# A two-layer mixer trunk with feed-forward blocks, planned onto five engines

A Trainium2 kernel in Tile, and a series of changes to it. Each change is traced through the code, then its result is given.

The kernel runs a delta-rule and attention mixer, a gated mixer and two feed-forward blocks over 256 tokens of width 2048. Every engine call is first recorded on stand-in tiles; `record` derives its `deps` from overlapping regions, and `h.group` chains the PE writes to one tile. `plan` then simulates the five engines, gives each tile a numbered place of its tag (58 for `unit`, 3 for `raw`, 6 each for `whi` and `wlo`) and returns the calls sorted by planned start. `run` issues them on real tiles with one tag for each place, so a tile's first write waits until the previous tile of that place is released. `dense` streams weights through `raw`, splits them on ACT and DVE into `hi` and `lo`, and accumulates three matmuls for each piece in PSUM.

## The inputs

The reference program's inputs, by name, type and shape:

~~~text
x: float32 [1, 256, 2048]
even_norm: float32 [1, 2048]
even_w_in: float32 [1, 2048, 5392]
even_conv: float32 [1, 4, 3072]
even_a_log: float32 [1, 8]
even_dt_bias: float32 [1, 8]
even_sinks: float32 [1, 16]
even_onorm: float32 [1, 128]
even_w_out: float32 [1, 2048, 2048]
odd_norm: float32 [1, 2048]
odd_w_in: float32 [1, 2048, 4096]
odd_ln_g: float32 [1, 2048]
odd_ln_b: float32 [1, 2048]
odd_w_s: float32 [1, 8, 128, 128]
odd_b_s: float32 [1, 8, 128]
odd_w_out: float32 [1, 2048, 2048]
ffn_norm: float32 [2, 2048]
ffn_w_gate: float32 [2, 2048, 5632]
ffn_w_up: float32 [2, 2048, 5632]
ffn_w_down: float32 [2, 5632, 2048]
final_norm: float32 [2048]
~~~

## The kernel

This version passes the check below.

~~~python
from collections import deque
from contextlib import ExitStack, contextmanager
import numpy as np
import concourse.bass as bass
import concourse.tile as tile
from concourse import mybir
F32 = mybir.dt.float32
F32R = mybir.dt.float32r
BF16 = mybir.dt.bfloat16
AF = mybir.ActivationFunctionType
ALU = mybir.AluOpType
AX = mybir.AxisListType
P = 128
D = 2048
SEQ = 256
NT = SEQ // P
KB = 4
CW = 512
NCH = D // CW
DFF = 5632
EPS = 1e-6
NEG = -1e30
A_Q, A_KV, B_W = 1024, 128, 1024
B_H, B_DH = 8, 128
OFF_KA = A_Q
OFF_Q = A_Q + 2 * A_KV
OFF_K = OFF_Q + B_W
OFF_V = OFF_K + B_W
OFF_Z = OFF_V + B_W
OFF_BETA = OFF_Z + B_W
EVEN_IN = OFF_BETA + 2 * B_H
EVEN_CHUNKS = [
    ("kvg", [(OFF_KA, OFF_Q), (OFF_BETA, EVEN_IN)]),
    ("qa0", [(0, 512)]),
    ("k0", [(OFF_K, OFF_K + 512)]),
    ("q0", [(OFF_Q, OFF_Q + 512)]),
    ("v0", [(OFF_V, OFF_V + 512)]),
    ("qa1", [(512, 1024)]),
    ("k1", [(OFF_K + 512, OFF_K + 1024)]),
    ("q1", [(OFF_Q + 512, OFF_Q + 1024)]),
    ("v1", [(OFF_V + 512, OFF_V + 1024)]),
    ("z0", [(OFF_Z, OFF_Z + 512)]),
    ("z1", [(OFF_Z + 512, OFF_Z + 1024)]),
]
PLAIN_CHUNKS = [[(n * CW, (n + 1) * CW)] for n in range(NCH)]
ODD_CHUNKS = [[(D + n * CW, D + (n + 1) * CW)] for n in range(NCH)] + PLAIN_CHUNKS
NFF = DFF // CW
FF_CHUNKS = [[(n * CW, (n + 1) * CW)] for n in range(NFF)]
def chunk_width(cols):
    return sum(b - a for a, b in cols)
C_TRI, C_TB, C_SU, C_H0, C_DMASK, C_ONE, C_AM, C_LVL, C_UP, C_SAME, C_DIAG = 0, 1, 2, 3, 4, 5, 6, 8, 10, 11, 12
NCONST = 16
SB = 16
class Op:
    __slots__ = ("call", "engine", "cost", "prio", "n", "table", "deps", "users", "missing", "avail", "start", "end",
                 "tiles", "nbytes")
class Held:
    __slots__ = ("tag", "writes", "reads", "left", "taken", "first", "last", "like", "place", "real", "group")
class Schedule:
    ENGINES = ("pe", "act", "dve", "pool", "sp")
    TABLES = {AF.Silu: "silu", AF.Gelu: "gelu", AF.Exp: "exp", AF.Ln: "ln"}
    def __init__(self, slots):
        self.ops, self.tiles, self.touched = [], {}, []
        self.slots = slots
        self.prio = 5
    def tile(self, t, tag):
        h = Held()
        h.like, h.place, h.real, h.group = t, None, None, []
        h.tag, h.writes, h.reads, h.left, h.taken, h.first, h.last = tag, [], [], 0, 0, None, None
        self.tiles[t.tensor.name] = h
        return t
    @staticmethod
    def region(ap):
        step, parts = ap.ap[0]
        p0, lo = divmod(ap.offset, step) if step else (0, ap.offset)
        return p0, p0 + parts, lo, lo + 1 + sum(st * (n - 1) for st, n in ap.ap[1:])
    def record(self, engine, f, args, kw, cost, table=None, nbytes=0):
        aps = [a for a in (*args, *kw.values()) if isinstance(a, bass.AP)]
        nout = 1 + ("accum_out" in kw)
        if nout == 2:
            aps = [aps[0], kw["accum_out"]] + [a for a in aps[1:] if a is not kw["accum_out"]]
        op = Op()
        op.call, op.engine, op.cost, op.prio, op.n = (f, args, kw), engine, cost, self.prio, len(self.ops)
        op.table, op.nbytes, op.users, op.avail, op.end = table, nbytes, [], 0.0, None
        deps, tiles = set(), {}
        for i, ap in enumerate(aps):
            h = self.tiles.get(ap.tensor.name)
            if h is None:
                continue
            if h.first is None:
                h.first = op.n
                self.touched.append(h)
            h.last = op.n
            if ap.tensor.name not in tiles:
                tiles[ap.tensor.name] = h
                h.left += 1
            a, b, c, d = self.region(ap)
            hit = lambda r: r[0] < b and a < r[1] and r[2] < d and c < r[3]
            deps.update(w for r, w in h.writes if hit(r))
            if i < nout:
                if engine == "pe":
                    deps.update(h.group)
                    h.group = [op]
                deps.update(w for r, w in h.reads if hit(r))
                inside = lambda r: a <= r[0] and r[1] <= b and c <= r[2] and r[3] <= d
                h.writes = [x for x in h.writes if not inside(x[0])]
                h.reads = [x for x in h.reads if not inside(x[0])]
                h.writes.append(((a, b, c, d), op))
            else:
                h.reads.append(((a, b, c, d), op))
        deps.discard(op)
        op.deps, op.tiles, op.missing = deps, list(tiles.values()), len(deps)
        for dep in deps:
            dep.users.append(op)
        self.ops.append(op)
    def run(self, ctx, tc):
        order = self.plan()
        pool = lambda name, **kw: ctx.enter_context(tc.tile_pool(name=name, bufs=1, **kw))
        pools = {True: pool("psum", space=bass.MemoryType.PSUM), False: pool("data")}
        ctx.enter_context(tc.manual_schedule())
        def real(a):
            h = self.tiles.get(a.tensor.name) if isinstance(a, bass.AP) else None
            if h is None:
                return a
            if h.real is None:
                tag = f"{h.tag}_{h.place}"
                t = h.like
                h.real = pools[t.space == bass.MemoryType.PSUM].tile(
                    list(t.shape), t.dtype, tag=tag, name=f"{tag}_{h.first}", bufs=1)
            r = bass.AP(h.real.tensor, a.offset, a.ap)
            return r if a.dtype == h.real.dtype else r.bitcast(a.dtype)
        for op in order:
            f, args, kw = op.call
            f(*map(real, args), **{k: real(a) for k, a in kw.items()})
    @staticmethod
    def hop(a, b):
        if a.nbytes:
            return 400.0 if b.engine == "act" else 0.0
        if a.engine == b.engine:
            return 127.0 if a.engine == "dve" else 0.0
        return 215.0 if b.engine == "pe" else 200.0 if a.engine == "pe" else 130.0
    def plan(self):
        import heapq
        free = dict.fromkeys(self.ENGINES, 0.0)
        waiting = {e: [] for e in free}
        ready = {e: [] for e in free}
        blocked = {tag: [] for tag in self.slots}
        room = {tag: deque(range(n)) for tag, n in self.slots.items()}
        held = {tag: np.zeros(len(self.ops) + 1, np.int32) for tag in self.slots}
        for h in self.touched:
            held[h.tag][h.first] += 1
            held[h.tag][h.last + 1] -= 1
        for v in held.values():
            np.cumsum(v, out=v)
        front = 0
        returns = []
        dma, table, done, order = 0.0, None, 0, []
        for op in self.ops:
            if not op.missing:
                heapq.heappush(waiting[op.engine], (0.0, op.n, op))
        def may_take(h):
            if not room[h.tag]:
                return False
            return h.first <= front or held[h.tag][front:h.first].max() < self.slots[h.tag]
        while done < len(self.ops):
            best = None
            for e in free:
                if ready[e]:
                    t = free[e]
                elif waiting[e]:
                    t = max(free[e], waiting[e][0][0])
                else:
                    continue
                if best is None or t < best[0]:
                    best = (t, e)
            if returns and (best is None or returns[0][0] <= best[0]):
                t, _, tag, place = heapq.heappop(returns)
                room[tag].append(place)
                for op in blocked[tag]:
                    heapq.heappush(waiting[op.engine], (max(op.avail, t), op.n, op))
                blocked[tag] = []
                continue
            assert best is not None, "no instruction can go on"
            t, e = best
            while waiting[e] and waiting[e][0][0] <= t:
                _, _, op = heapq.heappop(waiting[e])
                heapq.heappush(ready[e], (op.prio, op.n, op))
            op = heapq.heappop(ready[e])[2]
            first = [h for h in op.tiles if not h.taken]
            short = next((h for h in first if not may_take(h)), None)
            if short is not None:
                op.avail = free[e] = t
                blocked[short.tag].append(op)
                continue
            for h in first:
                h.place = room[h.tag].popleft()
                h.taken = 1
                held[h.tag][front:h.first] += 1
            cost = op.cost
            if op.table and op.table != table:
                table, cost = op.table, cost + 1283.0
            free[e] = end = t + cost
            if op.nbytes:
                dma = max(dma, t + 1600.0) + op.nbytes / 360.0
                end = dma + 1000.0
            op.start, op.end = t, end
            order.append(op)
            done += 1
            while front < len(self.ops) and self.ops[front].end is not None:
                front += 1
            for h in op.tiles:
                h.left -= 1
                h.taken = max(h.taken, end)
                if not h.left:
                    held[h.tag][front:h.last + 1] -= 1
                    heapq.heappush(returns, (h.taken + 100.0, done, h.tag, h.place))
            for u in op.users:
                u.missing -= 1
                u.avail = max(u.avail, end + self.hop(op, u))
                if not u.missing:
                    heapq.heappush(waiting[u.engine], (u.avail, u.n, u))
        order.sort(key=lambda op: op.start)
        return order
class Engine:
    def __init__(self, engine, key, schedule):
        self.engine, self.key, self.schedule = engine, key, schedule
    def __getattr__(self, name):
        f = getattr(self.engine, name)
        def record(*args, **kw):
            aps = [a for a in (*args, *kw.values()) if isinstance(a, bass.AP)]
            size = lambda a: a.free_size()
            n, k, table, nbytes = size(aps[0]), self.key, None, 0
            scalars = sum(size(a) == 1 for a in aps[1:] if a.tensor.name in self.schedule.tiles or True)
            if name == "dma_start":
                cost, nbytes = (1040.0 if k == "pool" else 60.0), 4 * P * n
            elif k == "pe":
                cost = 3.0 + (107.0 if name == "transpose" else
                              (1.0 if aps[1].dtype == F32R and n >= 256 else 4.0) * n / 2.4)
            elif k == "act":
                given = sum(not isinstance(kw.get(x, 0.0), float) for x in ("scale", "bias"))
                cost = (51.0 if aps[1].space == bass.MemoryType.PSUM else 93.0) + 0.833 * n + 93.0 * given
                if name == "activation":
                    table = self.schedule.TABLES.get(args[2])
                    cost += 93.0 * ("accum_out" in kw)
            elif k == "dve":
                n = size(aps[1]) if name in ("tensor_reduce", "bn_stats") else n
                cost = 69.0 + (0.521 if name == "tensor_scalar" else 1.042) * n + 60.0 * scalars
            else:
                cost = (165.0 if ALU.pow in args else 2.0) * n + (300.0 if n > 100 else 800.0)
            self.schedule.record(k, f, args, kw, cost, table, nbytes)
        return record
class Engines:
    pass
class Trunk:
    SLOTS = {"unit": 58, "wide": 4, "raw": 3, "whi": 6, "wlo": 6, "side": 4, "mm": 4, "yt": 2}
    SPARE = {"unit": 0, "wide": 0}
    def __init__(self, ctx, tc, t):
        self.tc, self.t = tc, t
        self.schedule = sch = Schedule({k: v - self.SPARE.get(k, 0) for k, v in self.SLOTS.items()})
        self.nc = nc = Engines()
        nc.tensor = Engine(tc.nc.tensor, "pe", sch)
        nc.scalar = Engine(tc.nc.scalar, "act", sch)
        nc.vector = Engine(tc.nc.vector, "dve", sch)
        nc.gpsimd = Engine(tc.nc.gpsimd, "pool", sch)
        nc.sync = Engine(tc.nc.sync, "sp", sch)
        nc.swdge = Engine(tc.nc.gpsimd, "pool", sch)
        pool = lambda name, **kw: ctx.enter_context(tc.tile_pool(name=name, bufs=1, **kw))
        self.sp = pool("stand_ins")
        self.pp = pool("stand_ins_psum", space=bass.MemoryType.PSUM)
        self.n = 0
    @contextmanager
    def prio(self, p):
        old, self.schedule.prio = self.schedule.prio, p
        yield
        self.schedule.prio = old
    def slot(self, shape, dtype, tag, pool=None):
        self.n += 1
        t = (pool or self.sp).tile(list(shape), dtype, tag=tag, name=f"{tag}_{self.n}", bufs=1)
        return self.schedule.tile(t, tag)
    def unit(self, dtype=F32, shape=(P, KB, P)):
        return self.slot(shape, dtype, "unit")
    def wide(self, shape):
        return self.slot(shape, F32, "wide")
    def side(self, *shape):
        return self.slot(shape, F32, "side", self.pp)
    def bank(self, w=CW):
        return self.slot((P, w), F32, "mm", self.pp)
    def keep(self, shape, name, dtype=F32):
        self.n += 1
        tag = f"{name}_{self.n}"
        self.schedule.slots[tag] = 1
        return self.slot(shape, dtype, tag)
    def small(self, shape, name):
        return self.keep(shape, name)
    def const(self, src, shape, name):
        c = self.keep(shape, name)
        self.nc.swdge.dma_start(c, src)
        return c
    def load_hidden(self, n):
        for t in range(NT):
            hx = self.keep((P, CW), "h")
            self.nc.sync.dma_start(hx, self.t["x"][t, n])
            self.h[t][n] = hx
    def load_consts(self):
        nc, t = self.nc, self.t
        self.ident = self.keep((P, P), "ident")
        nc.sync.dma_start(self.ident, t["ident"])
        self.gains = self.const(t["gains"], [P, 4, 16], "gains")
        self.junk = self.keep((P, CW), "junk", BF16)
        self.mhalf = self.keep((P, 8), "mhalf")
        nc.vector.memset(self.mhalf, -0.5)
    def load_tables(self):
        nc, t = self.nc, self.t
        self.ct = []
        for i in range(0, NCONST, 4):
            u = self.unit()
            nc.swdge.dma_start(u, t["ctab"][:, i:i + 4])
            self.ct += [u[:, k] for k in range(4)]
        self.conv = self.const(t["conv"], [P, 24, 4], "conv")
        row = t["rows"]
        rows = self.keep((P, 160), "rows")
        nc.swdge.dma_start(rows, row.partition_broadcast(P))
        self.dtb, self.alog = rows[:, 0:8], rows[:, 8:16]
        self.sinks, self.onorm = rows[:, 16:32], rows[:, 32:160]
        self.bs = self.const(t["bs"], [P, 8], "bs")
    def begin_norm(self):
        self.ss = self.small([P, NT, NCH], "ss")
        self.units = []
    def chunk_stats(self, n):
        for t in range(NT):
            junk = self.junk
            self.nc.scalar.activation(junk, self.h[t][n], AF.Square, accum_out=self.ss[:, t, n:n + 1])
    def end_norm(self):
        nc = self.nc
        tot = self.small([P, NT], "tot")
        nc.vector.tensor_reduce(tot, self.ss, AX.X, ALU.add)
        self.rstd = self.rsqrt(tot, [P, NT], 1.0 / D, EPS, "rstd")
    def rsqrt(self, x, shape, scale, eps, tag):
        nc = self.nc
        a = self.small(shape, tag + "a")
        nc.vector.tensor_scalar(a, x, scale, eps, ALU.mult, ALU.add)
        r = self.small(shape, tag)
        nc.gpsimd.tensor_tensor(r, a, self.mhalf[:, 0:shape[1]], ALU.pow)
        return r
    def new_unit(self):
        return [[self.unit(F32R), self.unit(F32R)] for _ in range(NT)]
    def split(self, src, pair):
        hi, lo = pair
        self.nc.scalar.copy(hi, src)
        self.nc.vector.tensor_tensor(lo, src, hi.bitcast(F32), ALU.subtract)
    def fill_unit(self, srcs, gain=None):
        nc = self.nc
        unit = []
        for t, src in enumerate(srcs):
            ps = self.tok_major(lambda k: src[:, k * P:(k + 1) * P])
            if gain is not None:
                tmp = self.unit()
                nc.vector.tensor_tensor(tmp, ps, gain.unsqueeze(2).to_broadcast([P, KB, P]), ALU.mult)
                ps = tmp
            unit.append([self.unit(F32R), self.unit(F32R)])
            self.split(ps, unit[t])
        return unit
    def dense(self, w, units, off, width=CW, pcs=None):
        nc = self.nc
        ps = [self.bank(width) for _ in range(NT)]
        pcs = range(len(units)) if pcs is None else pcs
        size = P * KB * width
        for unit, pc in zip(units, pcs):
            with self.prio(0):
                raw = self.slot((P, KB, width), F32, "raw")
                o = off + pc * size
                nc.sync.dma_start(raw, w[o:o + size].rearrange("(p k n) -> p k n", p=P, k=KB))
            for k in range(KB):
                with self.prio(0):
                    hi, lo = self.slot((P, width), F32R, "whi"), self.slot((P, width), F32R, "wlo")
                    nc.scalar.copy(hi, raw[:, k])
                    nc.vector.tensor_tensor(lo, raw[:, k], hi.bitcast(F32), ALU.subtract)
                with self.prio(9):
                    for t in range(NT):
                        xh, xl = unit[t]
                        st = pc == pcs[0] and k == 0
                        sp = pc == pcs[-1] and k == KB - 1
                        nc.tensor.matmul(ps[t], xh[:, k], hi, start=st, stop=False)
                        nc.tensor.matmul(ps[t], xh[:, k], lo, start=False, stop=False)
                        nc.tensor.matmul(ps[t], xl[:, k], hi, start=False, stop=sp)
        return ps
    def residual(self, n, ps):
        with self.prio(1):
            for t in range(NT):
                self.nc.vector.tensor_tensor(self.h[t][n], ps[t], self.h[t][n], ALU.add)
    def project(self, w, units, gain, pcs=None):
        self.begin_norm()
        size = D * CW if pcs is not None else len(units) * KB * P * CW
        for n in range(NCH):
            self.residual(n, self.dense(w, units, n * size, pcs=pcs))
            with self.prio(1):
                if gain is not None:
                    self.units.append(self.fill_unit([self.h[t][n] for t in range(NT)], gain[:, KB * n:KB * (n + 1)]))
                self.chunk_stats(n)
                if gain is None:
                    for t in range(NT):
                        self.nc.vector.tensor_tensor(self.h[t][n], self.h[t][n], self.gf[n], ALU.mult)
    def gate_columns(self, ps):
        ba = self.small([P, 2, NT, B_H], "ba")
        for t in range(NT):
            self.nc.scalar.activation(ba[:, :, t], ps[t][:, 256:272].rearrange("p (c h) -> p c h", c=2),
                                      AF.Identity, scale=self.rstd[:, t:t + 1])
        return ba
    def gates(self, ba):
        nc = self.nc
        k = lambda tag: self.small([P, NT, B_H], tag)
        beta, x, e, g = k("beta"), k("gx"), k("ge"), k("gg")
        nc.scalar.activation(beta, ba[:, 0], AF.Exp, scale=-1.0)
        nc.vector.tensor_scalar(beta, beta, 1.0, None, ALU.add)
        nc.vector.reciprocal(beta, beta)
        nc.vector.tensor_tensor(x, ba[:, 1], self.dtb.unsqueeze(1).to_broadcast([P, NT, B_H]), ALU.add)
        nc.scalar.activation(e, x, AF.Abs)
        nc.scalar.activation(e, e, AF.Exp, scale=-1.0)
        nc.scalar.activation(e, e, AF.Ln, bias=1.0)
        nc.vector.scalar_tensor_tensor(g, x, 0.0, e, ALU.max, ALU.add)
        ea = self.small([P, B_H], "ea")
        nc.scalar.activation(ea, self.alog, AF.Exp)
        nc.vector.tensor_scalar(ea, ea, -1.0, None, ALU.mult)
        nc.vector.tensor_tensor(g, g, ea.unsqueeze(1).to_broadcast([P, NT, B_H]), ALU.mult)
        cum = self.side(P, 4, NT, B_H)
        flat = lambda v: v.rearrange("p t h -> p (t h)")
        tri = self.ct[C_TRI]
        for i, c in enumerate((C_TRI, C_TB, C_SU, C_H0)):
            nc.tensor.matmul(flat(cum[:, i]), self.ct[c], flat(g), start=True, stop=True)
        gam, tb, tail, tail2 = k("gam"), k("tb"), self.small([P, B_H], "tail"), self.small([P, B_H], "tail2")
        nc.vector.tensor_copy(gam, cum[:, 0])
        nc.vector.tensor_copy(tb, cum[:, 1])
        nc.vector.tensor_copy(tail, cum[:, 2, 0])
        nc.vector.tensor_tensor(tail2, cum[:, 3, 1], tail, ALU.add)
        self.g, self.gam, self.tb, self.tails, self.beta = g, gam, tb, (tail, tail2), beta
    def decay(self, gr):
        nc = self.nc
        tri, dm = self.ct[C_TRI], self.ct[C_DMASK]
        dt = [self.unit() for _ in range(3)]
        tgs = []
        for t in range(NT):
            tg = self.unit()
            for h in range(4):
                nc.vector.tensor_scalar(tg[:, h], tri, self.g[:, t, 4 * gr + h:4 * gr + h + 1], None, ALU.mult)
            tgs.append(tg)
        for t, tg in enumerate(tgs):
            rep = self.side(P, 4, P)
            nc.tensor.matmul(rep.rearrange("p h i -> p (h i)"), self.ct[C_ONE],
                             tg.rearrange("p h i -> p (h i)"), start=True, stop=True)
            for h in range(4):
                hc = slice(4 * gr + h, 4 * gr + h + 1)
                nc.vector.scalar_tensor_tensor(dt[t][:, h, :64], rep[:, h, :64], self.gam[:, t, hc], dm[:, :64],
                                               ALU.subtract, ALU.add)
                nc.vector.scalar_tensor_tensor(dt[t][:, h, 64:], rep[:, h, 64:], self.tb[:, t, hc], dm[:, 64:],
                                               ALU.add, ALU.add)
                if t == 1:
                    nc.scalar.activation(dt[2][:, h, :64], rep[:, h, :64], AF.Exp, bias=self.tails[0][:, hc])
                    nc.scalar.activation(dt[2][:, h, 64:], rep[:, h, 64:], AF.Exp, bias=self.tails[1][:, hc])
            nc.scalar.activation(dt[t], dt[t], AF.Exp)
            for d, tj in ((dt[t], t),) + (((dt[2], 0),) if t == 1 else ()):
                nc.gpsimd.tensor_tensor(d, d, self.bc(self.beta[:, tj, 4 * gr:4 * gr + 4]), ALU.mult)
        return dt
    def zgate(self, ps):
        nc = self.nc
        zg = [self.unit() for _ in range(NT)]
        for t in range(NT):
            nc.scalar.activation(zg[t], ps[t].rearrange("p (h d) -> p h d", h=4), AF.Silu, scale=self.rstd[:, t:t + 1])
            nc.gpsimd.tensor_tensor(zg[t], zg[t], self.onorm.unsqueeze(1).to_broadcast([P, 4, P]), ALU.mult)
        return zg
    def tok_tile(self, ps):
        tok = [self.unit(shape=(P, CW)) for _ in range(NT)]
        for t in range(NT):
            self.nc.scalar.activation(tok[t], ps[t], AF.Identity, scale=self.rstd[:, t:t + 1])
        return tok
    def conv_silu(self, tok, cb):
        nc = self.nc
        out = [self.unit() for _ in range(NT)]
        for b in range(0, 4, 2):
            ch = self.side(P, 2, SEQ)
            for i in range(2):
                for t in range(NT):
                    nc.tensor.transpose(ch[:, i, t * P:(t + 1) * P], tok[t][:, (b + i) * P:(b + i + 1) * P],
                                        self.ident)
            y = self.unit(shape=(P, 2, SEQ))
            for i in range(2):
                w = self.conv[:, cb + b + i]
                nc.scalar.activation(y[:, i], ch[:, i], AF.Identity, scale=w[:, 3:4])
            for i in range(2):
                w = self.conv[:, cb + b + i]
                for s in range(1, 4):
                    nc.vector.scalar_tensor_tensor(y[:, i, s:], ch[:, i, :SEQ - s], w[:, 3 - s:4 - s], y[:, i, s:],
                                                   ALU.mult, ALU.add)
            for t in range(NT):
                nc.scalar.activation(out[t][:, b:b + 2], y[:, :, t * P:(t + 1) * P], AF.Silu)
        return out
    def tok_major(self, src):
        ps = self.side(P, 4, P)
        for h in range(4):
            self.nc.tensor.transpose(ps[:, h], src(h), self.ident)
        return ps
    def sumsq(self, ps, tag):
        ss = self.small([P, 4], tag)
        for h in range(4):
            junk = self.junk
            self.nc.scalar.activation(junk[:, :P], ps[:, h], AF.Square, accum_out=ss[:, h:h + 1])
        return ss
    def bc(self, v):
        return v.unsqueeze(2).to_broadcast([P, 4, P])
    def delta_k(self, gr, tok):
        nc = self.nc
        y = self.conv_silu(tok, 8 + 4 * gr)
        kn = []
        for t in range(NT):
            tk = self.tok_major(lambda h: y[t][:, h])
            r = self.rsqrt(self.sumsq(tk, "ssk"), [P, 4], 1.0, EPS, "rk")
            kn.append(self.unit())
            nc.vector.tensor_tensor(kn[t], tk, self.bc(r), ALU.mult)
        for t in range(NT):
            nc.scalar.copy(y[t], self.tok_major(lambda h: kn[t][:, h]))
        return y
    def delta_q(self, gr, tok):
        y = self.conv_silu(tok, 4 * gr)
        rq = []
        for t in range(NT):
            tk = self.tok_major(lambda h: y[t][:, h])
            rq.append(self.rsqrt(self.sumsq(tk, "ssq"), [P, 4], float(B_DH), EPS * B_DH, "rq"))
        return y, rq
    def delta_v(self, gr, tok):
        y = self.conv_silu(tok, 16 + 4 * gr)
        v = [self.unit() for _ in range(NT)]
        for t in range(NT):
            self.nc.scalar.copy(v[t], self.tok_major(lambda h: y[t][:, h]))
        return v
    def each_head(self, lhs, rhs, rows=slice(0, P)):
        ps = self.side(P, 4, P)
        for h in range(4):
            self.nc.tensor.matmul(ps[rows, h], lhs(h), rhs(h), start=True, stop=True)
        return ps
    def delta_pairs(self, kT, qT, dt):
        nc = self.nc
        kk, qk = [], []
        for n, (tj, ti) in enumerate(((0, 0), (1, 1), (0, 1))):
            for dst, other in ((kk, kT), (qk, qT)):
                u = self.unit()
                ps = self.each_head(lambda h: kT[tj][:, h], lambda h: other[ti][:, h])
                nc.vector.tensor_tensor(u, ps, dt[n], ALU.mult)
                dst.append(u)
        return kk, qk
    def delta_inverse(self, u):
        nc = self.nc
        nb = P // SB
        wide = self.wide([P, 4, SB, SB])
        def masked(um, c):
            nc.vector.tensor_tensor(um, u, self.ct[c].unsqueeze(1).to_broadcast([P, 4, P]), ALU.mult)
            return um
        uc = self.small([P, 4, SB], "uc")
        um = masked(self.unit(), C_UP)
        nc.vector.tensor_reduce(uc, um.rearrange("p h (b i) -> p h i b", b=nb), AX.X, ALU.add)
        diag = self.ct[C_DIAG][:, :SB]
        for h in range(4):
            nc.vector.tensor_tensor(wide[:, h], uc[:, h].unsqueeze(1).to_broadcast([P, SB, SB]),
                                    diag.unsqueeze(2).to_broadcast([P, SB, SB]), ALU.mult)
        for h in range(0, 4, 2):
            ps = self.side(P, 2, SB * SB)
            nc.tensor.matmul(ps.rearrange("p a b -> p (a b)"), self.ct[C_SAME],
                             wide[:, h:h + 2].rearrange("p h k i -> p (h k i)"), start=True, stop=True)
            nc.scalar.copy(wide[:, h:h + 2].rearrange("p h k i -> p h (k i)"), ps)
        yr = self.small([P, 4, SB], "yr")
        nc.vector.tensor_copy(yr, diag.unsqueeze(1).to_broadcast([P, 4, SB]))
        for k in range(SB - 1):
            tmp = self.slot((P, 4, SB), F32, "yt")
            w = SB - 1 - k
            nc.vector.tensor_tensor(tmp[:, :, :w], wide[:, :, k, k + 1:], yr[:, :, k:k + 1].to_broadcast([P, 4, w]),
                                    ALU.mult)
            nc.vector.tensor_tensor(yr[:, :, k + 1:], yr[:, :, k + 1:], tmp[:, :, :w], ALU.subtract)
        x, y = self.unit(), self.unit()
        same = self.ct[C_SAME].rearrange("p (b i) -> p b i", b=nb)
        for h in range(4):
            nc.vector.tensor_tensor(y[:, h].rearrange("p (b i) -> p b i", b=nb),
                                    yr[:, h].unsqueeze(1).to_broadcast([P, nb, SB]), same, ALU.mult)
        both = wide.rearrange("p h k i -> p (h k i)").rearrange("p (a h i) -> p a h i", a=2, h=4)
        ums = [masked(both[:, lv], C_LVL + lv) for lv in range(2)]
        nc.scalar.copy(x, self.tok_major(lambda h: y[:, h]))
        for lv in range(2):
            um = ums[lv]
            p = self.unit()
            nc.scalar.copy(p, self.each_head(lambda h: um[:, h], lambda h: x[:, h]))
            dy = self.each_head(lambda h: p[:, h], lambda h: y[:, h])
            if lv == 0:
                dx = self.each_head(lambda h: y[:, h], lambda h: p[:, h])
                nc.vector.tensor_tensor(x, x, dx, ALU.subtract)
            nc.vector.tensor_tensor(y, y, dy, ALU.subtract)
        return y
    def delta_apply(self, z, y, u, v):
        nc = self.nc
        lo, hi = slice(0, 64), slice(64, P)
        nc.scalar.copy(z, self.each_head(lambda h: y[:, h], lambda h: v[:, h]))
        p = self.unit()
        nc.scalar.copy(p[hi], self.each_head(lambda h: u[lo, h, hi], lambda h: z[lo, h], hi)[hi])
        dz = self.each_head(lambda h: y[hi, h, hi], lambda h: p[hi, h], hi)
        nc.vector.tensor_tensor(z[hi], z[hi], dz[hi], ALU.subtract)
    def delta(self, gr, kT, qT, rq, v):
        nc = self.nc
        dt = self.decay(gr)
        kk, qk = self.delta_pairs(kT, qT, dt)
        y = [self.delta_inverse(kk[t]) for t in range(NT)]
        z = [self.unit() for _ in range(NT)]
        self.delta_apply(z[0], y[0], kk[0], v[0])
        ws = self.each_head(lambda h: kk[2][:, h], lambda h: z[0][:, h])
        nc.vector.tensor_tensor(v[1], v[1], ws, ALU.subtract)
        out = []
        for t in range(NT):
            if t == 1:
                self.delta_apply(z[1], y[1], kk[1], v[1])
            o = self.side(P, 4, P)
            for h in range(4):
                if t == 1:
                    nc.tensor.matmul(o[:, h], qk[2][:, h], z[0][:, h], start=True, stop=False)
                nc.tensor.matmul(o[:, h], qk[t][:, h], z[t][:, h], start=(t == 0), stop=True)
            on = self.unit()
            nc.vector.tensor_tensor(on, o, self.bc(rq[t]), ALU.mult)
            r = self.rsqrt(self.sumsq(on, "sso"), [P, 4], 1.0 / B_DH, EPS, "ro")
            nc.vector.tensor_tensor(on, on, self.bc(r), ALU.mult)
            out.append(on)
        return out
    def delta_out(self, on, zg):
        unit = self.new_unit()
        for t in range(NT):
            self.nc.vector.tensor_tensor(on[t], on[t], zg[t], ALU.mult)
        for t in range(NT):
            self.split(self.tok_major(lambda h: on[t][:, h]), unit[t])
        return unit
    def attn_kv(self, ps):
        nc = self.nc
        self.va = self.small([P, NT, A_KV], "va")
        kk = self.unit(shape=(P, NT, 2, 2, 64))
        for t in range(NT):
            src = ps[t][:, 0:A_KV].rearrange("p (g d) -> p g d", g=2)
            for r in range(2):
                nc.scalar.activation(kk[:, t, :, r], src, AF.Identity, scale=self.rstd[:, t:t + 1])
            nc.scalar.activation(self.va[:, t], ps[t][:, A_KV:2 * A_KV], AF.Identity, scale=self.rstd[:, t:t + 1])
        return kk
    def attn_keys(self, kk):
        kT = self.unit(shape=(P, 2, NT, P))
        kt = self.side(P, 2, NT, P)
        for g in range(2):
            for t in range(NT):
                self.nc.tensor.transpose(kt[:, g, t], kk[:, t, g].rearrange("p r d -> p (r d)"), self.ident)
        self.nc.vector.tensor_copy(kT, kt)
        return kT
    def attention(self, kv, t, q, pair, kT):
        nc = self.nc
        sinks = self.sinks[:, 8 * kv:8 * kv + 8].rearrange("p (m r) -> p r m", r=2)
        qT = self.unit()
        nc.scalar.copy(qT, self.tok_major(lambda m: q[t][:, m * P:(m + 1) * P]))
        blocks = [(0, t)] if t == 0 else [(1, t - 1), (0, t)]
        nb = len(blocks)
        ss, dens, pTs = [], [], []
        for r in range(2):
            rows = slice(64 * r, 64 * r + 64)
            s = self.unit(shape=(P, 4, 1, P)) if nb == 1 else self.wide([P, 4, nb, P])
            for b, (own, kb) in enumerate(blocks):
                sc = self.side(P, 4, P)
                for m in range(4):
                    nc.tensor.matmul(sc[:, m], qT[rows, m], kT[rows, kv, kb], start=True, stop=True)
                nc.vector.tensor_tensor(s[:, :, b], sc, self.ct[C_AM + own].unsqueeze(1).to_broadcast([P, 4, P]),
                                        ALU.add)
            ss.append(s)
        for r, s in enumerate(ss):
            mx = self.small([P, 4], "mx")
            nc.vector.tensor_reduce(mx, s.rearrange("p m b j -> p m (b j)"), AX.X, ALU.max)
            nm, den, es = self.small([P, 4], "nm"), self.small([P, 4], "den"), self.small([P, 4], "es")
            nc.vector.scalar_tensor_tensor(nm, mx, 0.125, sinks[:, r], ALU.mult, ALU.max)
            nc.vector.tensor_tensor(es, sinks[:, r], nm, ALU.subtract)
            nc.vector.tensor_scalar(nm, nm, -1.0, None, ALU.mult)
            for m in range(4):
                sm = s[:, m].rearrange("p b j -> p (b j)")
                nc.scalar.activation(sm, sm, AF.Exp, bias=nm[:, m:m + 1], scale=0.125, accum_out=den[:, m:m + 1])
            nc.scalar.activation(es, es, AF.Exp)
            dens.append((den, es))
        for s, (den, es) in zip(ss, dens):
            flat = s.rearrange("p m b j -> p m (b j)")
            nc.vector.tensor_tensor(den, den, es, ALU.add)
            nc.vector.reciprocal(den, den)
            nc.vector.tensor_tensor(flat, flat, den.unsqueeze(2).to_broadcast([P, 4, nb * P]), ALU.mult)
        for s in ss:
            for b in range(nb):
                pT = self.unit()
                nc.scalar.copy(pT, self.tok_major(lambda m: s[:, m, b]))
                pTs.append(pT)
        out = self.side(P, 4, P)
        for r in range(2):
            rows = slice(64 * r, 64 * r + 64)
            for b, (own, kb) in enumerate(blocks):
                nc.tensor.matmul(out[rows].rearrange("p m i -> p (m i)"), self.va[:, kb, 64 * kv:64 * kv + 64],
                                 pTs[r * nb + b].rearrange("p m i -> p (m i)"), start=(b == 0), stop=(b == nb - 1))
        self.split(out, pair)
    def even_mixer(self, gain):
        units = self.units
        off, mix, outs, c = 0, [], [], {}
        for name, cols in EVEN_CHUNKS:
            ps = self.dense(self.t["even_in"], units, off, chunk_width(cols))
            off += D * chunk_width(cols)
            with self.prio(1):
                if name == "kvg":
                    self.end_norm()
                    ba, kk = self.gate_columns(ps), self.attn_kv(ps)
                else:
                    c[name] = self.zgate(ps) if name[0] == "z" else self.tok_tile(ps)
            if name == "kvg":
                self.load_tables()
                with self.prio(2):
                    self.gates(ba)
                    kT = self.attn_keys(kk)
            kind, i = name[:-1], int(name[-1]) if name[-1].isdigit() else 0
            with self.prio(2):
                if kind == "k":
                    keys = self.delta_k(i, c[name])
                elif kind == "q":
                    queries = self.delta_q(i, c[name])
                elif kind == "v":
                    outs.append(self.delta(i, keys, *queries, self.delta_v(i, c[name])))
            with self.prio(3):
                if kind == "qa":
                    mix.append(self.new_unit())
                    for t in range(NT):
                        self.attention(i, t, c[name], mix[i][t], kT)
        w = self.t["even_out"]
        for n in range(NCH):
            self.residual(n, self.dense(w, mix, n * D * CW, pcs=range(0, 2)))
        with self.prio(1):
            rest = [self.delta_out(outs[i], c[f"z{i}"]) for i in range(2)]
        self.project(w, rest, gain, pcs=range(2, 4))
    def odd_tables(self):
        nc = self.nc
        tri = self.unit(shape=(P, P))
        nc.swdge.dma_start(tri, self.t["ltri"])
        ws, rows = [], []
        for o in range(0, 8, 4):
            w = self.unit()
            nc.swdge.dma_start(w, self.t["ws"][:, o:o + 4])
            nc.gpsimd.tensor_tensor(w, w, tri.unsqueeze(1).to_broadcast([P, 4, P]), ALU.mult)
            ws += [w[:, i] for i in range(4)]
        for nm in ("lng", "lnb"):
            for n in range(NCH):
                u = self.unit(shape=(P, CW))
                nc.swdge.dma_start(u, self.t[nm][n * CW:(n + 1) * CW].partition_broadcast(P))
                rows.append(u)
        return ws, rows[:NCH], rows[NCH:]
    def odd_mixer(self, gain):
        nc = self.nc
        units = self.units
        w = self.t["odd_in"]
        with self.prio(8):
            ws, lg, lb = self.odd_tables()
        st = self.small([P, NT, NCH, 6], "bn")
        vs, act = [], []
        for n in range(2 * NCH):
            ps = self.dense(w, units, n * D * CW)
            with self.prio(1):
                if n == 0:
                    self.end_norm()
                us = [self.unit(shape=(P, CW)) for _ in range(NT)]
                for t in range(NT):
                    nc.scalar.activation(us[t], ps[t], AF.Gelu, scale=self.rstd[:, t:t + 1])
            if n < NCH:
                with self.prio(1):
                    for t in range(NT):
                        nc.vector.bn_stats(st[:, t, n], us[t])
                vs.append(us)
                if n == NCH - 1:
                    with self.prio(1):
                        mv = self.small([P, NT, 2], "mv")
                        for t in range(NT):
                            nc.vector.bn_aggr(mv[:, t], st[:, t])
                        lr = self.rsqrt(mv[:, :, 1], [P, NT], 1.0, EPS, "lr")
                    with self.prio(3):
                        for m in range(NCH):
                            for t in range(NT):
                                vt = vs[m][t]
                                nc.vector.tensor_scalar(vt, vt, mv[:, t, 0:1], lr[:, t:t + 1], ALU.subtract, ALU.mult)
                                nc.vector.tensor_tensor(vt, vt, lg[m], ALU.mult)
                                nc.vector.tensor_tensor(vt, vt, lb[m], ALU.add)
                continue
            m = n - NCH
            with self.prio(2):
                for t in range(NT):
                    sm = self.side(P, 2, 256)
                    for i in range(2):
                        c = slice(i * 256, (i + 1) * 256)
                        nc.tensor.matmul(sm[:, i], ws[2 * m + i], vs[m][t][:, c], start=True, stop=True)
                    for i in range(2):
                        c = slice(i * 256, (i + 1) * 256)
                        nc.vector.scalar_tensor_tensor(us[t][:, c], sm[:, i], self.bs[:, 2 * m + i:2 * m + i + 1],
                                                       us[t][:, c], ALU.add, ALU.mult)
                act.append(self.fill_unit(us))
        self.project(self.t["odd_out"], act, gain)
    def ffn(self, i, gain):
        nc = self.nc
        units, act = self.units, []
        for n in range(NFF):
            pg = self.dense(self.t[f"gate{i}"], units, n * D * CW)
            with self.prio(1):
                if n == 0:
                    self.end_norm()
                sg = [self.unit(shape=(P, CW)) for _ in range(NT)]
                for t in range(NT):
                    nc.scalar.activation(sg[t], pg[t], AF.Silu, scale=self.rstd[:, t:t + 1])
            pu = self.dense(self.t[f"up{i}"], units, n * D * CW)
            with self.prio(1):
                for t in range(NT):
                    nc.vector.scalar_tensor_tensor(sg[t], pu[t], self.rstd[:, t:t + 1], sg[t], ALU.mult, ALU.mult)
                act.append(self.fill_unit(sg))
        if gain is None:
            self.load_final()
        self.project(self.t[f"down{i}"], act, gain)
    def load_final(self):
        self.gf = []
        for n in range(NCH):
            u = self.unit(shape=(P, CW))
            self.nc.swdge.dma_start(u, self.t["final_g"][n * CW:(n + 1) * CW].partition_broadcast(P))
            self.gf.append(u)
    def finish(self):
        nc = self.nc
        self.end_norm()
        for n in range(NCH):
            for t in range(NT):
                o, r = self.unit(shape=(P, CW)), self.rstd[:, t:t + 1]
                if (n * NT + t) % 3 == 2:
                    nc.scalar.activation(o, self.h[t][n], AF.Identity, scale=r)
                else:
                    nc.vector.tensor_scalar(o, self.h[t][n], r, None, ALU.mult)
                nc.sync.dma_start(self.t["out"][t, n], o)
    def run(self):
        g = lambda i: self.gains[:, i]
        with self.prio(0):
            self.load_consts()
        self.begin_norm()
        self.h = [[None] * NCH for _ in range(NT)]
        for n in range(NCH):
            with self.prio(0):
                self.load_hidden(n)
            with self.prio(1):
                self.units.append(self.fill_unit([self.h[t][n] for t in range(NT)], g(0)[:, KB * n:KB * (n + 1)]))
        with self.prio(1):
            for n in range(NCH):
                self.chunk_stats(n)
        self.even_mixer(g(1))
        self.ffn(0, g(2))
        self.odd_mixer(g(3))
        self.ffn(1, None)
        with self.prio(1):
            self.finish()
def build(tc, tensors):
    with ExitStack() as ctx:
        with ExitStack() as stand_ins:
            trunk = Trunk(stand_ins, tc, tensors)
            trunk.run()
        trunk.schedule.run(ctx, tc)
def const_table():
    import numpy as np
    c = np.zeros((P, NCONST, P), np.float32)
    j, i = np.meshgrid(np.arange(P), np.arange(P), indexing="ij")
    same = (j // 64) == (i // 64)
    c[:, C_TRI] = same & (j <= i)
    c[:, C_TB] = np.where(i < 64, same & (j > i), -1.0 * (same & (j <= i)))
    c[:, C_SU] = j > i
    c[:, C_H0] = j < 64
    c[:, C_DMASK] = np.where(j <= i, 0.0, NEG)
    c[:, C_ONE] = 1.0
    c[:, C_AM] = np.where(i <= j, 0.0, NEG)
    c[:, C_AM + 1] = np.where(i > j, 0.0, NEG)
    for lv in range(2):
        s = SB << lv
        c[:, C_LVL + lv] = (j // (2 * s) == i // (2 * s)) & ((j // s) % 2 == 0) & ((i // s) % 2 == 1)
    c[:, C_SAME] = j // SB == i // SB
    c[:, C_UP] = (j // SB == i // SB) & (j < i)
    c[:, C_DIAG] = (j % SB == i) & (i < SB)
    return c, (j == i).astype(np.float32), (j <= i).astype(np.float32)
def layout(w, chunks):
    import numpy as np
    parts = []
    k = w.shape[0]
    for cols in chunks:
        c = np.concatenate([w[:, a:b] for a, b in cols], axis=1)
        parts.append(c.reshape(k // (KB * P), KB, P, -1).transpose(0, 2, 1, 3).ravel())
    return np.concatenate(parts)
def arrays_of(inputs):
    import numpy as np
    i = {k: np.asarray(v) for k, v in inputs.items()}
    col = lambda v: v.reshape(-1, P).T
    ctab, ident, ltri = const_table()
    a = {
        "x": i["x"].reshape(NT, P, NCH, CW).transpose(0, 2, 1, 3),
        "ctab": ctab,
        "ident": ident,
        "ltri": ltri,
        "gains": np.stack([col(i["even_norm"][0]), col(i["ffn_norm"][0]), col(i["odd_norm"][0]),
                           col(i["ffn_norm"][1])], axis=1),
        "conv": i["even_conv"][0].T.reshape(24, P, 4).transpose(1, 0, 2),
        "rows": np.concatenate([i["even_dt_bias"][0], i["even_a_log"][0], i["even_sinks"][0], i["even_onorm"][0]]),
        "bs": i["odd_b_s"][0].T,
        "ws": i["odd_w_s"][0].transpose(2, 0, 1),
        "lng": i["odd_ln_g"][0],
        "lnb": i["odd_ln_b"][0],
        "final_g": i["final_norm"],
        "even_in": layout(i["even_w_in"][0], [c for _, c in EVEN_CHUNKS]),
        "even_out": layout(i["even_w_out"][0], PLAIN_CHUNKS),
        "odd_in": layout(i["odd_w_in"][0], ODD_CHUNKS),
        "odd_out": layout(i["odd_w_out"][0], PLAIN_CHUNKS),
    }
    for l in range(2):
        a[f"gate{l}"] = layout(i["ffn_w_gate"][l], FF_CHUNKS)
        a[f"up{l}"] = layout(i["ffn_w_up"][l], FF_CHUNKS)
        a[f"down{l}"] = layout(i["ffn_w_down"][l], PLAIN_CHUNKS)
    return {k: np.ascontiguousarray(v) for k, v in a.items()}
OUT_SHAPE = (NT, NCH, P, CW)
def kernel(**inputs):
    import numpy as np
    import concourse.bacc as bacc
    from concourse.bass_utils import run_bass_kernel_spmd
    nc = bacc.Bacc("TRN2", target_bir_lowering=False, num_devices=1)
    arrays = {f"in_{k}": v for k, v in arrays_of(inputs).items()}
    tensors = {
        k[3:]: nc.dram_tensor(k, v.shape, mybir.dt.from_np(v.dtype), kind="ExternalInput").ap()
        for k, v in arrays.items()
    }
    tensors["out"] = nc.dram_tensor("out_0", OUT_SHAPE, F32, kind="ExternalOutput").ap()
    with tile.TileContext(nc) as tc:
        build(tc, tensors)
    r = run_bass_kernel_spmd(nc, [arrays], core_ids=[0])
    out = np.asarray(r.results[0]["out_0"])
    return np.ascontiguousarray(out.transpose(0, 2, 1, 3)).reshape(1, SEQ, D)
~~~

## The check

Each version is built for the chip and then run in the instruction-level simulator with its race detector on. The run must end, and the outputs must be finite and agree with the reference within bounds. A version can fail by a data race (a PSUM bank conflict among them), a semaphore race, a deadlock, NaN or inf, wrong values, a read of memory that it has not written, or a refusal by the build. The simulator fills memory that was never written with NaN and refuses most reads of bytes that still belong to an earlier tile. Tile gives a tile its slot at its first write; tiles of one tag take their slots in the order in which the code first writes them, while other ready work may be reordered; a deadlock over slots is found when the kernel is built.

## Change 1, to the kernel above

~~~diff
--- before.py
+++ after.py
@@ -52,12 +52,12 @@
 NCONST = 16
 SB = 16
 class Op:
-    __slots__ = ("call", "engine", "cost", "prio", "n", "table", "deps", "users", "missing", "avail", "start", "end",
+    __slots__ = ("call", "engine", "cost", "prio", "n", "table", "deps", "users", "missing", "avail", "end", "first",
                  "tiles", "nbytes")
 class Held:
     __slots__ = ("tag", "writes", "reads", "left", "taken", "first", "last", "like", "place", "real", "group")
 class Schedule:
-    ENGINES = ("pe", "act", "dve", "pool", "sp")
+    HOP = {"pe": 200.0, "act": 130.0, "dve": 130.0, "pool": 130.0, "sp": 100.0, "swdge": 100.0}
     TABLES = {AF.Silu: "silu", AF.Gelu: "gelu", AF.Exp: "exp", AF.Ln: "ln"}
     def __init__(self, slots):
         self.ops, self.tiles, self.touched = [], {}, []
@@ -132,16 +132,9 @@
         for op in order:
             f, args, kw = op.call
             f(*map(real, args), **{k: real(a) for k, a in kw.items()})
-    @staticmethod
-    def hop(a, b):
-        if a.nbytes:
-            return 400.0 if b.engine == "act" else 0.0
-        if a.engine == b.engine:
-            return 127.0 if a.engine == "dve" else 0.0
-        return 215.0 if b.engine == "pe" else 200.0 if a.engine == "pe" else 130.0
     def plan(self):
         import heapq
-        free = dict.fromkeys(self.ENGINES, 0.0)
+        free = dict.fromkeys(self.HOP, 0.0)
         waiting = {e: [] for e in free}
         ready = {e: [] for e in free}
         blocked = {tag: [] for tag in self.slots}
@@ -201,10 +194,10 @@
                 table, cost = op.table, cost + 1283.0
             free[e] = end = t + cost
             if op.nbytes:
-                dma = max(dma, t + 1600.0) + op.nbytes / 360.0
+                dma = max(dma, t + 1500.0) + op.nbytes / 345.0
                 end = dma + 1000.0
-            op.start, op.end = t, end
-            order.append(op)
+            op.end = end
+            order.append((t, done, op))
             done += 1
             while front < len(self.ops) and self.ops[front].end is not None:
                 front += 1
@@ -216,11 +209,11 @@
                     heapq.heappush(returns, (h.taken + 100.0, done, h.tag, h.place))
             for u in op.users:
                 u.missing -= 1
-                u.avail = max(u.avail, end + self.hop(op, u))
+                u.avail = max(u.avail, end + (self.HOP[e] if u.engine != e or op.nbytes else 0.0))
                 if not u.missing:
                     heapq.heappush(waiting[u.engine], (u.avail, u.n, u))
-        order.sort(key=lambda op: op.start)
-        return order
+        order.sort(key=lambda x: x[:2])
+        return [op for _, _, op in order]
 class Engine:
     def __init__(self, engine, key, schedule):
         self.engine, self.key, self.schedule = engine, key, schedule
@@ -232,21 +225,18 @@
             n, k, table, nbytes = size(aps[0]), self.key, None, 0
             scalars = sum(size(a) == 1 for a in aps[1:] if a.tensor.name in self.schedule.tiles or True)
             if name == "dma_start":
-                cost, nbytes = (1040.0 if k == "pool" else 60.0), 4 * P * n
+                cost, nbytes = (1040.0 if k == "swdge" else 60.0), 4 * P * n
             elif k == "pe":
-                cost = 3.0 + (107.0 if name == "transpose" else
-                              (1.0 if aps[1].dtype == F32R and n >= 256 else 4.0) * n / 2.4)
+                cost = 107.0 if name == "transpose" else (1.0 if aps[1].dtype == F32R else 4.0) * n / 2.4
             elif k == "act":
-                given = sum(not isinstance(kw.get(x, 0.0), float) for x in ("scale", "bias"))
-                cost = (51.0 if aps[1].space == bass.MemoryType.PSUM else 93.0) + 0.833 * n + 93.0 * given
+                cost = 60.0 + 0.833 * n + 93.0 * (not all(isinstance(kw.get(x, 0.0), float) for x in ("scale", "bias")))
                 if name == "activation":
                     table = self.schedule.TABLES.get(args[2])
-                    cost += 93.0 * ("accum_out" in kw)
             elif k == "dve":
                 n = size(aps[1]) if name in ("tensor_reduce", "bn_stats") else n
-                cost = 69.0 + (0.521 if name == "tensor_scalar" else 1.042) * n + 60.0 * scalars
+                cost = 75.0 + 1.042 * n + 60.0 * scalars
             else:
-                cost = (165.0 if ALU.pow in args else 2.0) * n + (300.0 if n > 100 else 800.0)
+                cost = 300.0 + (165.0 if ALU.pow in args else 2.0) * n
             self.schedule.record(k, f, args, kw, cost, table, nbytes)
         return record
 class Engines:
~~~

The change replaces the planner's cost figures and `hop` with a per-engine `HOP` table, and sorts the order by `(t, done)` in place of `op.start`. Two things are to be checked: whether the order `plan` returns still puts every op after its `deps` and after the last use of any place it takes over, and whether every key given to `Engine` is found in `free` and `HOP`.

An op enters `ready[e]` only when its `avail` is at most `t`, and a refusal sets `op.avail = free[e] = t`. So `free[e]` never lies before the `avail` of an op left in `ready[e]`, and because the smallest `t` is always picked, planned times never run backwards. A user's `avail` is at least its producer's `end`, and every cost is positive (60 for a DMA, 107 for a transpose), so its `t` is strictly larger than the producer's. A place enters `returns` at its last user's `end` plus 100 and reaches `room` only when that time is at most the best `t`, or when no op can be picked and the blocked ones are queued for that time, so its taker starts no earlier. Sorting by `(t, done)` keeps both orders whatever the estimates are. `may_take` counts `held` in op order, which the new figures do not change, so places stay reserved for the op at `front` and the `assert` is not reached.

`Engine` is given "pe", "act", "dve", "pool" and "sp"; `nc.swdge` also gets "pool". All five are keys of `HOP`, hence of `free`. The "swdge" entry is an empty queue that `continue` passes over, and loads through `nc.swdge` are merely costed at 60. No line reads `op.start` any more.

Verdict: it passes the check.

Result: the version passed the check.

## Change 2, on top of change 1

~~~diff
--- before.py
+++ after.py
@@ -55,7 +55,7 @@
     __slots__ = ("call", "engine", "cost", "prio", "n", "table", "deps", "users", "missing", "avail", "end", "first",
                  "tiles", "nbytes")
 class Held:
-    __slots__ = ("tag", "writes", "reads", "left", "taken", "first", "last", "like", "place", "real", "group")
+    __slots__ = ("tag", "writes", "reads", "left", "taken", "first", "last", "like", "place", "real")
 class Schedule:
     HOP = {"pe": 200.0, "act": 130.0, "dve": 130.0, "pool": 130.0, "sp": 100.0, "swdge": 100.0}
     TABLES = {AF.Silu: "silu", AF.Gelu: "gelu", AF.Exp: "exp", AF.Ln: "ln"}
@@ -65,7 +65,7 @@
         self.prio = 5
     def tile(self, t, tag):
         h = Held()
-        h.like, h.place, h.real, h.group = t, None, None, []
+        h.like, h.place, h.real = t, None, None
         h.tag, h.writes, h.reads, h.left, h.taken, h.first, h.last = tag, [], [], 0, 0, None, None
         self.tiles[t.tensor.name] = h
         return t
@@ -98,9 +98,6 @@
             hit = lambda r: r[0] < b and a < r[1] and r[2] < d and c < r[3]
             deps.update(w for r, w in h.writes if hit(r))
             if i < nout:
-                if engine == "pe":
-                    deps.update(h.group)
-                    h.group = [op]
                 deps.update(w for r, w in h.reads if hit(r))
                 inside = lambda r: a <= r[0] and r[1] <= b and c <= r[2] and r[3] <= d
                 h.writes = [x for x in h.writes if not inside(x[0])]
@@ -182,7 +179,7 @@
             first = [h for h in op.tiles if not h.taken]
             short = next((h for h in first if not may_take(h)), None)
             if short is not None:
-                op.avail = free[e] = t
+                op.avail = t
                 blocked[short.tag].append(op)
                 continue
             for h in first:
~~~

The change drops `h.group`, which chained PE writes to one tile, and no longer sets `free[e]` when an op is blocked on a slot. Two things are to be checked: whether each head's two matmuls into `o` in `delta` accumulate with no other head's `start=True` between them, and whether an op left in `ready[e]` starts no earlier than its own `avail`.

`o` is `self.side(P, 4, P)`, 512 fp32 on each partition, so four heads share one 2 KiB bank. The Trainium skill's PSUM page says that a starting matmul clears the whole bank's written-bits on the 32-partition quadrants it writes and that a later one overwrites where the bit is clear. Heads use disjoint columns, so without `h.group` no dep holds head 1's `start=True` behind head 0's second matmul. That fault concerns values; the build comes first.

At `n` = 10 `ffn(0)` needs 16 `units`, 40 `act` and 2 `sg` tiles, all 58. `tri` (priority 8) is refused until `units[0]`'s `hi` returns at r. A `load_final` load (priority 5) is then refused at r, `free["pool"]` stays at F, the end of `ffn(0)`'s `pow`, and `tri` starts at F.

Its DMA now precedes the `n` = 10 matmuls reading `hi`, yet waits for them. A `ws` load behind it on Pool stands first on a place `act[0]` vacates in `down`. ACT's copy into `act[0]` waits for that load, weight copies queue behind it, the `raw` places stay held, and those matmuls never come.

Verdict: it deadlocks.

Result: the version deadlocked.

~~~text
DeadlockException: Deadlock detected!
Tile unit_45_7956_8968 (needed by I-8969, InstDMACopy from kernel.py::131) is waiting for a slot of tag 'unit_45' of pool 'data' (bufs=1); all of that tag's slots are held by unit_45_3086_8581.
Tile raw_0_3766_9333 (needed by I-9334, InstDMACopy from kernel.py::131) is waiting for a slot of tag 'raw_0' of pool 'data' (bufs=1); all of that tag's slots are held by raw_0_3665_9185.
If the tiles on a line above must be live at the same time, raise bufs= for their tag or give some of them another tag.
  line 916, in kernel: with tile.TileContext(nc) as tc:
~~~

## Change 3, on top of change 1

~~~diff
--- before.py
+++ after.py
@@ -65,7 +65,6 @@
         self.prio = 5
     def tile(self, t, tag):
         h = Held()
-        h.like, h.place, h.real, h.group = t, None, None, []
         h.tag, h.writes, h.reads, h.left, h.taken, h.first, h.last = tag, [], [], 0, 0, None, None
         self.tiles[t.tensor.name] = h
         return t
@@ -98,9 +97,6 @@
             hit = lambda r: r[0] < b and a < r[1] and r[2] < d and c < r[3]
             deps.update(w for r, w in h.writes if hit(r))
             if i < nout:
-                if engine == "pe":
-                    deps.update(h.group)
-                    h.group = [op]
                 deps.update(w for r, w in h.reads if hit(r))
                 inside = lambda r: a <= r[0] and r[1] <= b and c <= r[2] and r[3] <= d
                 h.writes = [x for x in h.writes if not inside(x[0])]
@@ -113,32 +109,13 @@
         for dep in deps:
             dep.users.append(op)
         self.ops.append(op)
-    def run(self, ctx, tc):
-        order = self.plan()
-        pool = lambda name, **kw: ctx.enter_context(tc.tile_pool(name=name, bufs=1, **kw))
-        pools = {True: pool("psum", space=bass.MemoryType.PSUM), False: pool("data")}
-        ctx.enter_context(tc.manual_schedule())
-        def real(a):
-            h = self.tiles.get(a.tensor.name) if isinstance(a, bass.AP) else None
-            if h is None:
-                return a
-            if h.real is None:
-                tag = f"{h.tag}_{h.place}"
-                t = h.like
-                h.real = pools[t.space == bass.MemoryType.PSUM].tile(
-                    list(t.shape), t.dtype, tag=tag, name=f"{tag}_{h.first}", bufs=1)
-            r = bass.AP(h.real.tensor, a.offset, a.ap)
-            return r if a.dtype == h.real.dtype else r.bitcast(a.dtype)
-        for op in order:
-            f, args, kw = op.call
-            f(*map(real, args), **{k: real(a) for k, a in kw.items()})
-    def plan(self):
+    def run(self):
         import heapq
         free = dict.fromkeys(self.HOP, 0.0)
         waiting = {e: [] for e in free}
         ready = {e: [] for e in free}
         blocked = {tag: [] for tag in self.slots}
-        room = {tag: deque(range(n)) for tag, n in self.slots.items()}
+        room = dict(self.slots)
         held = {tag: np.zeros(len(self.ops) + 1, np.int32) for tag in self.slots}
         for h in self.touched:
             held[h.tag][h.first] += 1
@@ -167,8 +144,8 @@
                 if best is None or t < best[0]:
                     best = (t, e)
             if returns and (best is None or returns[0][0] <= best[0]):
-                t, _, tag, place = heapq.heappop(returns)
-                room[tag].append(place)
+                t, _, tag = heapq.heappop(returns)
+                room[tag] += 1
                 for op in blocked[tag]:
                     heapq.heappush(waiting[op.engine], (max(op.avail, t), op.n, op))
                 blocked[tag] = []
@@ -182,11 +159,11 @@
             first = [h for h in op.tiles if not h.taken]
             short = next((h for h in first if not may_take(h)), None)
             if short is not None:
-                op.avail = free[e] = t
+                op.avail = t
                 blocked[short.tag].append(op)
                 continue
             for h in first:
-                h.place = room[h.tag].popleft()
+                room[h.tag] -= 1
                 h.taken = 1
                 held[h.tag][front:h.first] += 1
             cost = op.cost
@@ -206,14 +183,16 @@
                 h.taken = max(h.taken, end)
                 if not h.left:
                     held[h.tag][front:h.last + 1] -= 1
-                    heapq.heappush(returns, (h.taken + 100.0, done, h.tag, h.place))
+                    heapq.heappush(returns, (h.taken + 100.0, done, h.tag))
             for u in op.users:
                 u.missing -= 1
                 u.avail = max(u.avail, end + (self.HOP[e] if u.engine != e or op.nbytes else 0.0))
                 if not u.missing:
                     heapq.heappush(waiting[u.engine], (u.avail, u.n, u))
         order.sort(key=lambda x: x[:2])
-        return [op for _, _, op in order]
+        for _, _, op in order:
+            f, args, kw = op.call
+            f(*args, **kw)
 class Engine:
     def __init__(self, engine, key, schedule):
         self.engine, self.key, self.schedule = engine, key, schedule
@@ -254,9 +233,10 @@
         nc.gpsimd = Engine(tc.nc.gpsimd, "pool", sch)
         nc.sync = Engine(tc.nc.sync, "sp", sch)
         nc.swdge = Engine(tc.nc.gpsimd, "pool", sch)
-        pool = lambda name, **kw: ctx.enter_context(tc.tile_pool(name=name, bufs=1, **kw))
-        self.sp = pool("stand_ins")
-        self.pp = pool("stand_ins_psum", space=bass.MemoryType.PSUM)
+        pool = lambda name, **kw: ctx.enter_context(tc.tile_pool(name=name, **kw))
+        self.cp = pool("consts", bufs=1)
+        self.sp = pool("data", bufs=1)
+        self.pp = pool("psum", bufs=1, space=bass.MemoryType.PSUM)
         self.n = 0
     @contextmanager
     def prio(self, p):
@@ -265,7 +245,7 @@
         self.schedule.prio = old
     def slot(self, shape, dtype, tag, pool=None):
         self.n += 1
-        t = (pool or self.sp).tile(list(shape), dtype, tag=tag, name=f"{tag}_{self.n}", bufs=1)
+        t = (pool or self.sp).tile(list(shape), dtype, tag=tag, name=f"{tag}_{self.n}", bufs=self.SLOTS[tag])
         return self.schedule.tile(t, tag)
     def unit(self, dtype=F32, shape=(P, KB, P)):
         return self.slot(shape, dtype, "unit")
@@ -279,7 +259,7 @@
         self.n += 1
         tag = f"{name}_{self.n}"
         self.schedule.slots[tag] = 1
-        return self.slot(shape, dtype, tag)
+        return self.schedule.tile(self.cp.tile(list(shape), dtype, name=tag), tag)
     def small(self, shape, name):
         return self.keep(shape, name)
     def const(self, src, shape, name):
@@ -841,12 +821,12 @@
         self.ffn(1, None)
         with self.prio(1):
             self.finish()
+        self.schedule.run()
 def build(tc, tensors):
     with ExitStack() as ctx:
-        with ExitStack() as stand_ins:
-            trunk = Trunk(stand_ins, tc, tensors)
-            trunk.run()
-        trunk.schedule.run(ctx, tc)
+        trunk = Trunk(ctx, tc, tensors)
+        ctx.enter_context(tc.manual_schedule())
+        trunk.run()
 def const_table():
     import numpy as np
     c = np.zeros((P, NCONST, P), np.float32)
~~~

The change issues planned calls directly on Tile's rotating tiles, replacing stand-ins and planned places, and drops `h.group` and the `free[e]` update. Two things are to be checked: whether the sorted order puts each call after its `deps` and each first write after a slot of its tag is released, and whether no other head's `start=True` falls between one head's two matmuls into `o`.

The `odd_tables` loads have no deps and priority 8; `load_final`'s have priority 5. `ffn(0)` alone fills 58 `unit` slots at `n` = 10, and so does `ffn(1)`, so `may_take` admits tables once `ffn(0)` gives tiles back, while `load_final` is still refused. A return at r moves them all into `ready["pool"]`. A `load_final` load is refused at r, `free["pool"]` stays at F, the end of `ffn(0)`'s `pow`, and the first table loads start from F, 60 apart.

Sorted by `t`, these loads are issued early in `ffn(0)`, and all but `tri` keep their slots until `odd_mixer` uses them. With k of them held, 16 `units`, 4n `act`, 2 `sg` and k tables pass 58 at `n` = 10 or earlier, so ACT's write of an `sg` tile finds no slot. `units` leave after `n` = 10, `act` in `down`, the `ws` and row tables in `odd_mixer`, and all need that write. Weight copies queue behind it on ACT, so three `raw` slots stay held and SP stops.

In `o` no dep now keeps another head's `start=True` out of a pair. That is a second fault, but one of values, and the build stops first.

Verdict: it deadlocks.

Result: the version deadlocked.

~~~text
DeadlockException: Deadlock detected!
Tile unit_1812_1877 (needed by I-10182, InstActivation from kernel.py::195) is waiting for a slot of tag 'unit' of pool 'data' (bufs=58); all of that tag's slots are held by unit_1008_1073, unit_1009_1074, unit_1012_1077, unit_1013_1078, unit_1036_1101, unit_1037_1102, unit_1040_1105, unit_1041_1106, unit_1064_1129, unit_1065_1130, unit_1068_1133, unit_1069_1134, unit_1092_1157, unit_1093_1158, unit_1096_1161, unit_1097_1162, unit_1180_1245, unit_1181_1246, unit_1183_1248, unit_1184_1249, unit_1264_1329, unit_1265_1330, unit_1267_1332, unit_1268_1333, unit_1348_1413, unit_1349_1414, unit_1351_ [cut]
[cut]
~~~
